# A change to a kernel

A Trainium2 kernel in Tile. Each change is traced through the code before it is run; then its result is given, and at the end why.

## The inputs

From the reference program:

~~~python
D_MODEL = 1024
BATCH = 1
SEQ = 1024
DEPTH = 2
N_MIXERS = 2
N_GLA = (DEPTH + 1) // 2
N_DIFF = DEPTH // 2
GLA_HEADS = 4
GLA_DK = D_MODEL // 2
GLA_DV = D_MODEL
GLA_HK = GLA_DK // GLA_HEADS
GLA_HV = GLA_DV // GLA_HEADS
GLA_GATE_RANK = 16
GLA_TAU = 16.0
GLA_CHUNK = 64
DIFF_HEADS = 8
DIFF_HEAD_DIM = D_MODEL // (2 * DIFF_HEADS)
Q_BLOCK = 128
D_FF = -(-8 * D_MODEL // (3 * 256)) * 256
NORM_EPS = 1e-6
SUBLN_EPS = 1e-5
kernel_name = "hybrid_gla_diffattn_swiglu"
_drawn_inputs = setup_inputs
def setup_inputs(seed: int = 0) -> dict:
    key = jax.random.key(seed)
    ks = jax.random.split(key, 20)
    D = D_MODEL
    def w(k, shape, fan_in):
        return jax.random.normal(k, shape, jnp.float32) * fan_in ** -0.5
    def gain(k, shape):
        return 1.0 + 0.02 * jax.random.normal(k, shape, jnp.float32)
    gla_in_w = 2 * GLA_DK + 2 * GLA_DV
    return {
        "x": jax.random.normal(ks[0], (BATCH, SEQ, D), jnp.float32),
        "gla_w_in": w(ks[1], (N_GLA, D, gla_in_w), D),
        "gla_w_gate_a": w(ks[2], (N_GLA, D, GLA_GATE_RANK), D),
        "gla_w_gate_b": w(ks[3], (N_GLA, GLA_GATE_RANK, GLA_DK), GLA_GATE_RANK),
        "gla_b_gate": 0.1 * jax.random.normal(ks[4], (N_GLA, GLA_DK), jnp.float32),
        "gla_norm": gain(ks[5], (N_GLA, GLA_HV)),
        "gla_w_out": w(ks[6], (N_GLA, GLA_DV, D), GLA_DV),
        "diff_w_in": w(ks[7], (N_DIFF, D, 3 * D), D),
        "diff_lam_q1": 0.1 * jax.random.normal(ks[8], (N_DIFF, DIFF_HEAD_DIM), jnp.float32),
        "diff_lam_k1": 0.1 * jax.random.normal(ks[9], (N_DIFF, DIFF_HEAD_DIM), jnp.float32),
        "diff_lam_q2": 0.1 * jax.random.normal(ks[10], (N_DIFF, DIFF_HEAD_DIM), jnp.float32),
        "diff_lam_k2": 0.1 * jax.random.normal(ks[11], (N_DIFF, DIFF_HEAD_DIM), jnp.float32),
        "diff_norm": gain(ks[12], (N_DIFF, 2 * DIFF_HEAD_DIM)),
        "diff_w_out": w(ks[13], (N_DIFF, D, D), D),
        "norm_mixer": gain(ks[14], (DEPTH, D)),
        "norm_ffn": gain(ks[15], (DEPTH, D)),
        "ffn_w_in": w(ks[16], (DEPTH, D, 2 * D_FF), D),
        "ffn_w_out": w(ks[17], (DEPTH, D_FF, D), D_FF),
        "norm_final": gain(ks[18], (D,)),
    }
def setup_inputs(seed=0):
    import zlib
    import numpy as np
    out = dict(_drawn_inputs(seed))
    spreads = {}
    factors = {'gla_norm': 3.797,
     'diff_lam_k1': 8.0,
     'diff_lam_q2': 8.0,
     'diff_norm': 6.419,
     'norm_ffn': 2.761,
     'norm_final': 2.902}
    for name, (base, spread) in spreads.items():
        noise = np.random.default_rng([zlib.crc32(name.encode()), seed]).standard_normal(out[name].shape)
        drawn = base * np.exp(spread * noise) if base else spread * noise
        out[name] = __import__('jax').numpy.asarray(drawn.astype(out[name].dtype))
    for name, factor in factors.items():
        out[name] = (out[name] * factor).astype(out[name].dtype)
    return out
~~~

## The kernel

This version passes the check below.

~~~python
import math
from contextlib import ExitStack
import concourse.bass as bass
import concourse.tile as tile
from concourse import mybir
from concourse._compat import with_exitstack
F32 = mybir.dt.float32
F32R = mybir.dt.float32r
BF16 = mybir.dt.bfloat16
U8 = mybir.dt.uint8
AF = mybir.ActivationFunctionType
ALU = mybir.AluOpType
AX = mybir.AxisListType
P = 128
S = 1024
D = 1024
KD = D // P
NH = 2
HT = S // NH
GH = 4
CPH = HT // P
DH = 8
DFT = 22
LEVELS = (64, 32, 16, 8, 4, 2, 1)
LAMBDA_INIT = 0.8 - 0.6 * math.exp(-0.3 * 1)
def merge(main, filler):
    if not main:
        return list(filler)
    out, done = [], 0
    n, k = len(main), len(filler)
    for i, f in enumerate(main):
        out.append(f)
        upto = (i + 1) * k // n
        out.extend(filler[done:upto])
        done = upto
    return out
def emit(steps):
    for f in steps:
        f()
@with_exitstack
def trunk_kernel(ctx: ExitStack, tc: tile.TileContext, xT, gin, gv, ga, gb, gout,
                 din, dv, dout, fin, fout, vecs, lamv, outT):
    nc = tc.nc
    mm = nc.tensor.matmul
    const = ctx.enter_context(tc.tile_pool(name="const", bufs=1))
    xpool = ctx.enter_context(tc.tile_pool(name="xpool", bufs=1))
    hpool = ctx.enter_context(tc.tile_pool(name="hpool", bufs=1))
    wpool = ctx.enter_context(tc.tile_pool(name="wpool", bufs=4))
    tmp = ctx.enter_context(tc.tile_pool(name="tmp", bufs=2))
    psA = ctx.enter_context(tc.tile_pool(name="psA", bufs=3, space=bass.MemoryType.PSUM))
    ident = const.tile([P, P], F32, name="ident")
    identb = const.tile([P, P], BF16, name="identb")
    ones = const.tile([P, P], F32, name="ones")
    cmask = const.tile([P, P], BF16, name="cmask")
    vec = const.tile([P, 48], F32, name="vec")
    neglam = const.tile([P, 1], F32, name="neglam")
    gdiff = const.tile([P, 1], F32, name="gdiff")
    eps6 = const.tile([P, 1], F32, name="eps6")
    eps5 = const.tile([P, 1], F32, name="eps5")
    xt = [[xpool.tile([P, HT], F32, name=f"x{k}_{s}") for s in range(NH)] for k in range(KD)]
    for s in range(NH):
        for k in range(KD):
            nc.sync.dma_start(out=xt[k][s], in_=xT[k * P:(k + 1) * P, s * HT:(s + 1) * HT])
    nc.scalar.dma_start(out=vec, in_=vecs)
    nc.vector.memset(ones, 1.0)
    nc.vector.memset(eps6, 1e-6)
    nc.vector.memset(eps5, 1e-5)
    nc.gpsimd.affine_select(out=ident, in_=ones, pattern=[[-1, P]], base=0, channel_multiplier=1,
                            compare_op=ALU.is_equal, fill=0.0)
    nc.vector.tensor_copy(out=identb, in_=ident)
    nc.vector.memset(cmask, 0.0)
    nc.gpsimd.affine_select(out=cmask, in_=cmask, pattern=[[-1, P]], base=0, channel_multiplier=1,
                            compare_op=ALU.is_ge, fill=-1e30)
    dots = const.tile([P, 2], F32, name="dots")
    def lam_consts():
        lamb = tmp.tile([P, HT], F32, name="sq", bufs=2)[:, :256].rearrange("p (a b) -> p a b", a=4)
        nc.scalar.dma_start(out=lamb, in_=lamv.partition_broadcast(P))
        pr = tmp.tile([P, HT], F32, name="sq", bufs=2)[:, :128].rearrange("p (a b) -> p a b", a=2)
        for i in range(2):
            nc.vector.tensor_tensor(out=pr[:, i, :], in0=lamb[:, 2 * i, :], in1=lamb[:, 2 * i + 1, :], op=ALU.mult)
        nc.vector.reduce_sum(out=dots, in_=pr, axis=AX.X)
        nc.scalar.activation(out=dots, in_=dots, func=AF.Exp)
        nc.vector.tensor_tensor(out=neglam, in0=dots[:, 1:2], in1=dots[:, 0:1], op=ALU.subtract)
        nc.vector.tensor_scalar(out=neglam, in0=neglam, scalar1=-LAMBDA_INIT, scalar2=None, op0=ALU.add)
        nc.vector.tensor_scalar(out=gdiff, in0=vec[:, 42:43], scalar1=1.0 - LAMBDA_INIT, scalar2=None,
                                op0=ALU.mult)
    def load_w(src, pool=None):
        raw = wpool.tile([P, 1024], F32, name="wraw", bufs=2)
        pool = pool or wpool
        hi = pool.tile([P, 1024], F32R, name="whi")
        lo = pool.tile([P, 1024], F32R, name="wlo")
        nc.sync.dma_start(out=raw, in_=src)
        nc.scalar.copy(out=hi, in_=raw)
        nc.vector.tensor_tensor(out=lo, in0=raw, in1=hi.bitcast(F32), op=ALU.subtract)
        return hi, lo
    def split(hi, lo, src):
        ins = nc.scalar.copy(out=hi, in_=src)
        nc.vector.tensor_tensor(out=lo, in0=src, in1=hi.bitcast(F32), op=ALU.subtract)
        return ins
    def mm3(ps, ahi, alo, bhi, blo, start, stop):
        mm(ps, ahi, bhi, start=start, stop=False)
        mm(ps, ahi, blo, start=False, stop=False)
        mm(ps, alo, bhi, start=False, stop=stop)
    def rstd_of(sqsum, n, eps, pspool, tag):
        ps = pspool.tile([P, HT], F32, name="ps_n", tag=tag)
        mm(ps, ones, sqsum, start=True, stop=True)
        rs = tmp.tile([P, HT], F32, name="rs", bufs=1)
        t = tmp.tile([P, HT], F32, name="sq", bufs=2)
        nc.scalar.activation(out=rs, in_=ps, func=AF.Ln, scale=1.0 / n, bias=eps6 if eps == 1e-6 else eps5)
        nc.scalar.activation(out=rs, in_=rs, func=AF.Exp, scale=-0.5)
        nc.vector.scalar_tensor_tensor(out=t, in0=ps, scalar=n * eps, in1=rs, op0=ALU.add, op1=ALU.mult)
        nc.vector.scalar_tensor_tensor(out=t, in0=t, scalar=-0.5 / n, in1=rs, op0=ALU.mult, op1=ALU.mult)
        nc.vector.scalar_tensor_tensor(out=rs, in0=t, scalar=1.5, in1=rs, op0=ALU.add, op1=ALU.mult)
        return rs
    def rms_stats(s):
        acc = tmp.tile([P, HT], F32, name="sqacc", bufs=1)
        for k in range(KD):
            if k == 0:
                nc.scalar.activation(out=acc, in_=xt[k][s], func=AF.Square)
            else:
                sq = tmp.tile([P, HT], F32, name="sq", bufs=2)
                nc.scalar.activation(out=sq, in_=xt[k][s], func=AF.Square)
                nc.vector.tensor_tensor(out=acc, in0=acc, in1=sq, op=ALU.add)
        return rstd_of(acc, D, 1e-6, psA, "psA")
    hh = [[None] * NH for _ in range(KD)]
    hl = [[None] * NH for _ in range(KD)]
    def norm_h(gcol, s):
        rs = rms_stats(s)
        for k in range(KD):
            t = tmp.tile([P, HT], F32, name="sq", bufs=2)
            nc.vector.scalar_tensor_tensor(out=t, in0=xt[k][s], scalar=vec[:, gcol + k:gcol + k + 1],
                                           in1=rs, op0=ALU.mult, op1=ALU.mult)
            hh[k][s] = hpool.tile([P, HT], F32R, name=f"hh{k}_{s}")
            hl[k][s] = hpool.tile([P, HT], F32R, name=f"hl{k}_{s}")
            split(hh[k][s], hl[k][s], t)
    def h_of(s):
        return [hh[k][s] for k in range(KD)], [hl[k][s] for k in range(KD)]
    def proj_half(w, s, ps):
        hi, lo = w
        for k in range(KD):
            mm3(ps, hi[:, k * P:(k + 1) * P], lo[:, k * P:(k + 1) * P], hh[k][s], hl[k][s],
                k == 0, k == KD - 1)
    def proj_group(items, s):
        for k in range(KD):
            for (hi, lo), ps in items:
                mm3(ps, hi[:, k * P:(k + 1) * P], lo[:, k * P:(k + 1) * P], hh[k][s], hl[k][s],
                    k == 0, k == KD - 1)
    def out_half(wts, acts, s, m, pool=None):
        ps = psA.tile([P, HT], F32, name="psA") if pool is None else pool.tile([P, HT], F32, name="psF")
        n = len(wts)
        for i, ((hi, lo), (ah, al)) in enumerate(zip(wts, acts)):
            mm3(ps, hi[:, m * P:(m + 1) * P], lo[:, m * P:(m + 1) * P], ah, al, i == 0, i == n - 1)
        nc.vector.tensor_tensor(out=xt[m][s], in0=xt[m][s], in1=ps, op=ALU.add)
    norm_h(0, 0)
    with ExitStack() as pc:
        gp = pc.enter_context(tc.tile_pool(name="gp", bufs=1))
        psB = pc.enter_context(tc.tile_pool(name="psB", bufs=5, space=bass.MemoryType.PSUM))
        spare = {"s": None, "i": 0}
        def work():
            if spare["s"] is None:
                return gp.tile([P, HT], F32, name="u", bufs=6)
            i = spare["i"] = (spare["i"] + 1) % 22
            if i >= 16:
                return gp.tile([P, HT], F32, name="u", bufs=6)
            return hpool.tile([P, HT], F32, name="u", tag=f"h{'hl'[i % 2]}{i // 2}_{spare['s']}")
        gbt = gp.tile([P, 512], F32, name="gbt")
        nc.scalar.dma_start(out=gbt, in_=gb)
        attn = [gp.tile([P, HT], F32, name=f"attn{i}") for i in range(2)]
        g1 = [gp.tile([P, HT], F32, name=f"g1_{s}") for s in range(NH)]
        umat = gp.tile([P, P], F32, name="umat")
        masks = {}
        tl = {}
        def gate1(s):
            w = load_w(ga)
            ps = psA.tile([P, HT], F32, name="psA")
            proj_half(w, s, ps)
            nc.vector.tensor_copy(out=g1[s], in_=ps)
            nc.vector.memset(g1[s][32:33, :], 1.0)
        def build_masks():
            nc.gpsimd.memset(umat, 1.0 / 16.0)
            nc.gpsimd.affine_select(out=umat, in_=umat, pattern=[[1, P]], base=0, channel_multiplier=-1,
                                    compare_op=ALU.is_ge, fill=0.0)
            for a in attn:
                nc.gpsimd.memset(a, 0.0)
            for m in LEVELS + (0,):
                n = 512 if m == 0 else 256
                mf = work()[:, :n]
                nc.gpsimd.memset(mf, 1.0)
                mk = gp.tile([P, n], U8, name=f"mask{m}")
                if m == 0:
                    nc.gpsimd.affine_select(out=mf, in_=mf, pattern=[[0, CPH], [-1, P]], base=0,
                                            channel_multiplier=1, compare_op=ALU.is_equal, fill=0.0)
                else:
                    nb = P // (2 * m)
                    nc.gpsimd.affine_select(out=mf, in_=mf, pattern=[[0, CPH], [-2 * m, nb], [0, m]], base=0,
                                            channel_multiplier=1, compare_op=ALU.is_ge, fill=0.0)
                    nc.gpsimd.affine_select(out=mf, in_=mf, pattern=[[0, CPH], [2 * m, nb], [0, m]],
                                            base=m - 1, channel_multiplier=-1, compare_op=ALU.is_ge, fill=0.0)
                nc.gpsimd.tensor_copy(out=mk, in_=mf)
                masks[m] = mk
        def qk_out(which, u, ps):
            t = gp.tile([P, HT], F32, name=which, bufs=2)
            if which == "q":
                nc.scalar.mul(t, ps, 128 ** -0.5)
            else:
                nc.scalar.copy(out=t, in_=ps)
            tl[which, u] = t
        def norm_late():
            with tc.issue_after(tl["done", GH - 2].ins):
                norm_h(0, 1)
        def qkv_steps(u):
            s, h = divmod(u, GH)
            steps = []
            def qk(which, idx):
                w = load_w(gin[idx])
                ps = psA.tile([P, HT], F32, name="psA")
                proj_half(w, s, ps)
                qk_out(which, u, ps)
            def vstep(t, c):
                if t == 0:
                    c["w"] = [load_w(gv[h, i]) for i in range(2)]
                if t % 2 == 0:
                    c["ps"] = psA.tile([P, HT], F32, name="psA")
                    tl["v", u, t // 2] = gp.tile([P, 2, 256], F32, name=f"v{t // 2}", bufs=2)
                ps = c["ps"][:, (t % 2) * 256:(t % 2 + 1) * 256]
                o = t * P
                for k in range(KD):
                    hi, lo = c["w"][k // 4]
                    j = (k % 4) * 256
                    mm3(ps, hh[k][s][:, o:o + P], hl[k][s][:, o:o + P], hi[:, j:j + 256], lo[:, j:j + 256],
                        k == 0, k == KD - 1)
                if t % 2 == 1:
                    nc.scalar.copy(out=tl["v", u, t // 2].rearrange("p a b -> p (a b)"), in_=c["ps"])
            cv = {}
            if u > 0:
                steps.append(lambda: qk("q", h))
                steps.append(lambda: qk("k", 4 + h))
            for t in range(CPH):
                steps.append(lambda t=t: vstep(t, cv))
            if u == GH:
                steps.insert(0, norm_late)
                steps.append(lambda: gate1(1))
            return steps
        def r_steps(u):
            s, h = divmod(u, GH)
            def rstep(vt):
                w = load_w(gin[8 + 2 * h + vt])
                ps = psA.tile([P, HT], F32, name="psA")
                proj_half(w, s, ps)
                t = gp.tile([P, HT], F32, name=f"sr{vt}")
                nc.scalar.copy(out=t, in_=ps)
                tl["r", u, vt] = t
            return [lambda vt=vt: rstep(vt) for vt in range(2)]
        def unit_steps(u):
            s, h = divmod(u, GH)
            c = {}
            steps = []
            at = attn[u % 2]
            def gate():
                zp = psB.tile([P, HT], F32, name="psB")
                for t in range(CPH):
                    mm(zp[:, t * P:(t + 1) * P], g1[s][:, t * P:(t + 1) * P], gbt[:, h * P:(h + 1) * P],
                       start=True, stop=True)
                e = work()
                nc.scalar.activation(out=e, in_=zp, func=AF.Abs)
                nc.scalar.activation(out=e, in_=e, func=AF.Exp, scale=-1.0)
                nc.scalar.activation(out=e, in_=e, func=AF.Ln, bias=1.0)
                gk = work()
                nc.vector.scalar_tensor_tensor(out=gk, in0=zp, scalar=0.0, in1=e, op0=ALU.min, op1=ALU.subtract)
                bp = psB.tile([P, HT], F32, name="psB")
                for t in range(CPH):
                    mm(bp[:, t * P:(t + 1) * P], gk[:, t * P:(t + 1) * P], umat, start=True, stop=True)
                c["b"] = work()
                nc.scalar.copy(out=c["b"], in_=bp)
            steps.append(gate)
            def level(m):
                q, k, b = tl["q", u], tl["k", u], c["b"]
                v4 = lambda t: t.rearrange("p (n two m) -> p n two m", two=2, m=m)
                bv, qv, kv, av = v4(b), v4(q), v4(k), v4(at)
                n = HT // (2 * m)
                mid = bv[:, :, 0, m - 1:m].broadcast_to([P, n, m])
                L = work()
                Lv = v4(L)
                ps = psB.tile([P, HT], F32, name="psB")
                nc.vector.tensor_tensor(out=Lv[:, :, 1, :], in0=bv[:, :, 1, :], in1=mid, op=ALU.subtract)
                if m > 1:
                    nc.vector.tensor_tensor(out=Lv[:, :, 0, :], in0=mid, in1=bv[:, :, 0, :], op=ALU.subtract)
                    nc.scalar.activation(out=L, in_=L, func=AF.Exp)
                    nc.vector.tensor_tensor(out=Lv[:, :, 0, :], in0=Lv[:, :, 0, :], in1=kv[:, :, 0, :], op=ALU.mult)
                    st = L
                else:
                    nc.scalar.activation(out=Lv[:, :, 1, :], in_=Lv[:, :, 1, :], func=AF.Exp)
                    st = k
                nc.vector.tensor_tensor(out=Lv[:, :, 1, :], in0=Lv[:, :, 1, :], in1=qv[:, :, 1, :], op=ALU.mult)
                nb = n // CPH
                for t in range(CPH):
                    mm(ps[:, t * 64:(t + 1) * 64].rearrange("p (n m) -> p n m", m=m),
                       st[:, t * P:(t + 1) * P], Lv[:, t * nb:(t + 1) * nb, 1, :], start=True, stop=True)
                w = lambda t: t.rearrange("p (n m) -> p n m", m=m)
                nc.vector.copy_predicated(out=av[:, :, 1, :], mask=w(masks[m]), data=w(ps[:, :256]))
            def diag():
                q, k = tl["q", u], tl["k", u]
                ps = psB.tile([P, HT], F32, name="psB")
                for t in range(CPH):
                    sl = slice(t * P, (t + 1) * P)
                    mm(ps[:, sl], k[:, sl], q[:, sl], start=True, stop=True)
                nc.vector.copy_predicated(out=at, mask=masks[0], data=ps)
            def kdec():
                k, b = tl["k", u], c["b"]
                c["n"] = CPH if s == 0 else CPH - 1
                kd = work()
                b3 = b.rearrange("p (c t) -> p c t", t=P)
                nc.vector.tensor_tensor(out=kd.rearrange("p (c t) -> p c t", t=P),
                                        in0=b3[:, :, P - 1:P].broadcast_to([P, CPH, P]), in1=b3, op=ALU.subtract)
                nc.scalar.activation(out=kd, in_=kd, func=AF.Exp)
                nc.vector.tensor_tensor(out=kd, in0=kd, in1=k, op=ALU.mult)
                tp = psB.tile([P, HT], F32, name="psB")
                for t in range(c["n"]):
                    nc.tensor.transpose(tp[:, t * P:(t + 1) * P], kd[:, t * P:(t + 1) * P], ident)
                c["kdT"] = work()
                nc.scalar.copy(out=c["kdT"][:, :c["n"] * P], in_=tp[:, :c["n"] * P])
            def qdec():
                eb = work()
                nc.scalar.activation(out=eb, in_=c["b"], func=AF.Exp)
                c["last"] = gp.tile([P, CPH], F32, name="last", bufs=2)
                nc.vector.tensor_copy(out=c["last"], in_=eb.rearrange("p (c t) -> p c t", t=P)[:, :, P - 1])
                nc.vector.tensor_tensor(out=eb, in0=eb, in1=tl["q", u], op=ALU.mult)
                c["qe"] = eb
            def state():
                kdT, last = c["kdT"], c["last"]
                for t in range(c["n"]):
                    if t % 2 == 0:
                        kv = psB.tile([P, HT], F32, name="psB")
                    cc = s * CPH + t
                    kvp = kv[:, (t % 2) * 256:(t % 2 + 1) * 256]
                    mm(kvp, kdT[:, t * P:(t + 1) * P], tl["v", u, t // 2][:, t % 2, :], start=True, stop=True)
                    if t == CPH - 1:
                        st = gp.tile([P, 256], F32, name=f"sth{h}")
                    else:
                        st = gp.tile([P, 256], F32, name="st", bufs=3)
                    if cc == 0:
                        nc.vector.tensor_copy(out=st, in_=kvp)
                    else:
                        nc.vector.scalar_tensor_tensor(out=st, in0=tl["s", h, cc], scalar=last[:, t:t + 1],
                                                       in1=kvp, op0=ALU.mult, op1=ALU.add)
                    tl["s", h, cc + 1] = st
            def outp(vt):
                ps = psB.tile([P, HT], F32, name="psB")
                vs = slice(vt * P, (vt + 1) * P)
                for t in range(CPH):
                    cc = s * CPH + t
                    sl = slice(t * P, (t + 1) * P)
                    mm(ps[:, sl], tl["v", u, t // 2][:, t % 2, vs], at[:, sl], start=True, stop=cc == 0)
                    if cc > 0:
                        mm(ps[:, sl], tl["s", h, cc][:, vs], c["qe"][:, sl], start=False, stop=True)
                o = work()
                nc.scalar.copy(out=o, in_=ps)
                c["o", vt] = o
            def norm():
                for vt in range(2):
                    nc.scalar.activation(out=tl["r", u, vt], in_=tl["r", u, vt], func=AF.Silu)
                nc.scalar.preload_act_table_set("natural_log_exp_and_others")
                acc = tmp.tile([P, HT], F32, name="sqacc", bufs=1)
                sq = tmp.tile([P, HT], F32, name="sq", bufs=2)
                nc.scalar.activation(out=acc, in_=c["o", 0], func=AF.Square)
                nc.scalar.activation(out=sq, in_=c["o", 1], func=AF.Square)
                nc.vector.tensor_tensor(out=acc, in0=acc, in1=sq, op=ALU.add)
                rs = rstd_of(acc, 256, 1e-6, psB, "psB")
                for vt in range(2):
                    o = c["o", vt]
                    nc.vector.scalar_tensor_tensor(out=o, in0=o, scalar=vec[:, 40 + vt:41 + vt],
                                                   in1=tl["r", u, vt], op0=ALU.mult, op1=ALU.mult)
                    nc.vector.tensor_tensor(out=o, in0=o, in1=rs, op=ALU.mult)
                    oh = gp.tile([P, HT], F32R, name=f"oh{vt}", bufs=1)
                    ol = gp.tile([P, HT], F32R, name=f"ol{vt}", bufs=1)
                    tl["done", u] = split(oh, ol, o)
                    tl["on", u, vt] = (oh, ol)
            steps.append(lambda: level(64))
            steps.append(kdec)
            steps.append(lambda: level(32))
            steps.append(qdec)
            steps.append(lambda: level(16))
            steps.append(state)
            for m in (8, 4, 2, 1):
                steps.append(lambda m=m: level(m))
            steps.append(diag)
            for vt in range(2):
                steps.append(lambda vt=vt: outp(vt))
            steps.append(norm)
            return steps
        def out_steps(u):
            s, h = divmod(u, GH)
            c = {}
            def one(m):
                if m == 0:
                    c["w"] = [load_w(gout[(2 * h + i) * P:(2 * h + i + 1) * P, :]) for i in range(2)]
                out_half(c["w"], [tl["on", u, vt] for vt in range(2)], s, m)
            return [lambda m=m: one(m) for m in range(KD)]
        w0 = [load_w(ga), load_w(gin[0]), load_w(gin[4])]
        pss = [psA.tile([P, HT], F32, name="psA") for _ in range(3)]
        proj_group(list(zip(w0, pss)), 0)
        nc.vector.tensor_copy(out=g1[0], in_=pss[0])
        nc.vector.memset(g1[0][32:33, :], 1.0)
        qk_out("q", 0, pss[1])
        qk_out("k", 0, pss[2])
        build_masks()
        lam_consts()
        emit(qkv_steps(0))
        NU = NH * GH
        for u in range(NU):
            fill = r_steps(u)
            if u > 0:
                fill += out_steps(u - 1)
            if u + 1 < NU:
                fill += qkv_steps(u + 1)
            spare["s"] = {0: 1, 1: 1, 2: 1, 4: 0, 5: 0, 6: 0}.get(u)
            emit(merge(unit_steps(u), fill))
            if u == NU - 2:
                with tc.issue_after(tl["done", u].ins):
                    norm_h(16, 0)
        emit(out_steps(NU - 1))
    def swiglu(layer, gcol, next_norm, first=0):
        with ExitStack() as pc:
            fp = pc.enter_context(tc.tile_pool(name=f"fp{layer}", bufs=2, reuse_waits="tile"))
            psF = pc.enter_context(tc.tile_pool(name=f"psF{layer}", bufs=5, space=bass.MemoryType.PSUM,
                                                reuse_waits="tile"))
            acts = {}
            wts = {}
            def load_in(f):
                wts[f] = (load_w(fin[layer, f]), load_w(fin[layer, DFT + f]))
            def inp(f, s):
                wg, wu = wts[f]
                pg = psA.tile([P, HT], F32, name="psA")
                proj_half(wg, s, pg)
                pu = psA.tile([P, HT], F32, name="psA")
                proj_half(wu, s, pu)
                sg = fp.tile([P, HT], F32, name="sg")
                nc.scalar.activation(out=sg, in_=pg, func=AF.Silu)
                nc.vector.tensor_tensor(out=sg, in0=sg, in1=pu, op=ALU.mult)
                ah = fp.tile([P, HT], F32R, name="ah", bufs=8)
                al = fp.tile([P, HT], F32R, name="al", bufs=8)
                split(ah, al, sg)
                acts[f, s] = (ah, al)
            def load_out(fs, pool):
                return [load_w(fout[layer, f * P:(f + 1) * P, :], pool) for f in fs]
            def outp(w, fs, s):
                for m in range(KD):
                    out_half(w, [acts[f, s] for f in fs], s, m, psF)
            load_in(0)
            load_in(1)
            inp(0, first)
            inp(1, first)
            norm_h(gcol, 1 - first)
            inp(0, 1 - first)
            inp(1, 1 - first)
            NC = DFT // 2
            for c in range(1, NC):
                for f in (2 * c, 2 * c + 1):
                    load_in(f)
                    inp(f, 0)
                    inp(f, 1)
                if c < NC - 1:
                    w = load_out((2 * c - 2, 2 * c - 1), fp)
                    outp(w, (2 * c - 2, 2 * c - 1), 0)
                    outp(w, (2 * c - 2, 2 * c - 1), 1)
            fa, fb = (2 * NC - 4, 2 * NC - 3), (2 * NC - 2, 2 * NC - 1)
            wa = load_out(fa, fp)
            wb = load_out(fb, None)
            outp(wa, fa, 0)
            outp(wb, fb, 0)
            next_norm()
            outp(wa, fa, 1)
            outp(wb, fb, 1)
    swiglu(0, 16, lambda: norm_h(8, 0))
    with ExitStack() as pc:
        ap = pc.enter_context(tc.tile_pool(name="ap", bufs=1, reuse_waits="tile"))
        psS = pc.enter_context(tc.tile_pool(name="psS", bufs=2, space=bass.MemoryType.PSUM, reuse_waits="tile"))
        psC = pc.enter_context(tc.tile_pool(name="psC", bufs=1, space=bass.MemoryType.PSUM, reuse_waits="tile"))
        ql = [[ap.tile([P, HT], F32R, name=f"ql{i}_{m}") for m in range(2)] for i in range(2)]
        for i in range(2):
            for m in range(2):
                nc.gpsimd.memset(ql[i][m][64:128, :].bitcast(F32), 0.0)
        tl = {}
        scale = 64 ** -0.5
        def dproj_steps(n):
            cq, ck, cv = {}, {}, {}
            def qstep(s):
                if "w" not in cq:
                    cq["w"] = load_w(din[n])
                ps = psA.tile([P, HT], F32, name="psA")
                proj_half(cq["w"], s, ps)
                for m in range(2):
                    src = ps[64 * m:64 * m + 64, :]
                    hi = ap.tile([P, HT], F32R, name=f"qh{m}", bufs=2)
                    nc.scalar.copy(out=hi[0:64, :], in_=src)
                    nc.scalar.copy(out=hi[64:128, :], in_=src)
                    nc.vector.tensor_tensor(out=ql[s][m][0:64, :], in0=src, in1=hi[0:64, :].bitcast(F32),
                                            op=ALU.subtract)
                    tl["q", n, s, m] = (hi, ql[s][m])
            def kstep(s):
                if "w" not in ck:
                    ck["w"] = load_w(din[DH + n])
                ps = psA.tile([P, HT], F32, name="psA")
                proj_half(ck["w"], s, ps)
                for m in range(2):
                    src = ps[64 * m:64 * m + 64, :]
                    kk = ap.tile([P, HT], F32R, name=f"kk{m}", bufs=3)
                    nc.scalar.copy(out=kk[0:64, :], in_=src)
                    nc.vector.tensor_tensor(out=kk[64:128, :], in0=src, in1=kk[0:64, :].bitcast(F32),
                                            op=ALU.subtract)
                    tl["k", n, s, m] = kk
            def vstep(t):
                if t == 0:
                    cv["w"] = [load_w(dv[n // 2, i]) for i in range(2)]
                    tl["v", n // 2] = ap.tile([P, 8, 256], F32, name="vd", bufs=1)
                if t % 2 == 0:
                    cv["ps"] = psA.tile([P, HT], F32, name="psA")
                ps = cv["ps"][:, (t % 2) * 256:(t % 2 + 1) * 256]
                s, o = t // CPH, (t % CPH) * P
                for k in range(KD):
                    hi, lo = cv["w"][k // 4]
                    j = (k % 4) * 256
                    mm3(ps, hh[k][s][:, o:o + P], hl[k][s][:, o:o + P], hi[:, j:j + 256], lo[:, j:j + 256],
                        k == 0, k == KD - 1)
                if t % 2 == 1:
                    nc.scalar.copy(out=tl["v", n // 2][:, t - 1:t + 1, :].rearrange("p a b -> p (a b)"),
                                   in_=cv["ps"])
            Q = [lambda s=s: qstep(s) for s in range(NH)]
            K = [lambda s=s: kstep(s) for s in range(NH)]
            V = [lambda t=t: vstep(t) for t in range(8)] if n % 2 == 0 else []
            return Q, K, V
        def att_steps(n, s):
            v = n % 2
            c = {}
            def scores(i):
                W = (i + 1) * P
                o = (i % CPH) * P
                sums = []
                for m in range(2):
                    qh, qlo = tl["q", n, s, m]
                    sp = psS.tile([P, S], F32, name="sp")
                    for b in range((W + HT - 1) // HT):
                        w = min(HT, W - b * HT)
                        kk = tl["k", n, b, m]
                        out = sp[:, b * HT:b * HT + w]
                        lastb = b * HT + w == W
                        mm(out, qh[:, o:o + P], kk[:, :w], start=True, stop=False)
                        mm(out, qlo[:, o:o + P], kk[:, :w], start=False, stop=not lastb)
                        if lastb:
                            mm(sp[:, W - P:W], identb, cmask, start=False, stop=True)
                    mx = ap.tile([P, 1], F32, name="mx", bufs=4)
                    nc.vector.reduce_max(out=mx, in_=sp[:, :W], axis=AX.X)
                    nc.vector.tensor_scalar(out=mx, in0=mx, scalar1=-scale, scalar2=None, op0=ALU.mult)
                    p = ap.tile([P, S], F32, name=f"p{m}", bufs=2 - m)
                    sm = ap.tile([P, 1], F32, name="sm", bufs=6)
                    nc.scalar.activation(out=p[:, :W], in_=sp[:, :W], func=AF.Exp, scale=scale, bias=mx,
                                         accum_out=sm)
                    nc.vector.reciprocal(out=sm, in_=sm)
                    if m == 1:
                        nc.vector.tensor_tensor(out=sm, in0=sm, in1=neglam, op=ALU.mult)
                    c["p", i, m] = p
                    sums.append(sm)
                p0, p1 = c["p", i, 0], c["p", i, 1]
                nc.vector.tensor_scalar(out=p0[:, :W], in0=p0[:, :W], scalar1=sums[0], scalar2=None, op0=ALU.mult)
                nc.vector.scalar_tensor_tensor(out=p0[:, :W], in0=p1[:, :W], scalar=sums[1], in1=p0[:, :W],
                                               op0=ALU.mult, op1=ALU.add)
            def values(i):
                o = (i % CPH) * P
                p0 = c["p", i, 0]
                aT = ap.tile([P, S], F32, name="aT", bufs=1)
                for b0 in range(0, i + 1, 4):
                    nb = min(4, i + 1 - b0)
                    tp = psC.tile([P, HT], F32, name="psC")
                    for j in range(nb):
                        nc.tensor.transpose(tp[:, j * P:(j + 1) * P], p0[:, (b0 + j) * P:(b0 + j + 1) * P], ident)
                    nc.scalar.copy(out=aT[:, b0 * P:(b0 + nb) * P], in_=tp[:, :nb * P])
                op = psC.tile([P, HT], F32, name="psC")
                for j in range(i + 1):
                    mm(op[:, :P], tl["v", n // 2][:, j, v * P:(v + 1) * P], aT[:, j * P:(j + 1) * P],
                       start=j == 0, stop=j == i)
                if o == 0:
                    c["o"] = tmp.tile([P, HT], F32, name="sqacc", bufs=1)
                nc.scalar.copy(out=c["o"][:, o:o + P], in_=op[:, :P])
            def dnorm():
                o = c["o"]
                sq = tmp.tile([P, HT], F32, name="sq", bufs=2)
                nc.scalar.activation(out=sq, in_=o, func=AF.Square)
                rs = rstd_of(sq, 128, 1e-5, psC, "psC")
                nc.vector.scalar_tensor_tensor(out=o, in0=o, scalar=gdiff, in1=rs, op0=ALU.mult, op1=ALU.mult)
                oh = ap.tile([P, HT], F32R, name="doh", bufs=2)
                ol = ap.tile([P, HT], F32R, name="dol", bufs=2)
                split(oh, ol, o)
                tl["on", n, s] = (oh, ol)
            i0 = s * CPH
            st = [lambda: scores(i0)]
            for i in range(i0, i0 + CPH):
                if i + 1 < i0 + CPH:
                    st.append(lambda i=i: scores(i + 1))
                st.append(lambda i=i: values(i))
            st.append(dnorm)
            return st
        def dout_steps(n, s):
            c = wout.setdefault(n, {})
            def one(m):
                if "w" not in c:
                    c["w"] = [load_w(dout[n * P:(n + 1) * P, :])]
                out_half(c["w"], [tl["on", n, s]], s, m)
            return [lambda m=m: one(m) for m in range(KD)]
        wout = {}
        nc.scalar.preload_act_table_set("natural_log_exp_and_others")
        proj = [dproj_steps(n) for n in range(DH)]
        Q, K, V = proj[0]
        emit([Q[0], K[0]] + V[:4])
        norm_h(8, 1)
        for n in range(DH - 1):
            Q, K, V = proj[n]
            dprev = dout_steps(n - 1, 1) if n > 0 else []
            if n > 0:
                emit(V[:4])
            emit(merge(att_steps(n, 0), [Q[1], K[1]] + merge(dprev, V[4:])))
            Q, K, V = proj[n + 1]
            emit(merge(att_steps(n, 1), [Q[0], K[0]] + dout_steps(n, 0)))
        n = DH - 1
        emit([K[1], Q[1]])
        emit(merge(att_steps(n, 1), dout_steps(n - 1, 1)))
        emit(dout_steps(n, 1))
        norm_h(24, 1)
        emit(att_steps(n, 0))
        emit(dout_steps(n, 0))
    def final(s):
        rs = rms_stats(s)
        for k in range(KD):
            nc.vector.scalar_tensor_tensor(out=xt[k][s], in0=xt[k][s], scalar=vec[:, 32 + k:33 + k], in1=rs,
                                           op0=ALU.mult, op1=ALU.mult)
            nc.sync.dma_start(out=outT[k * P:(k + 1) * P, s * HT:(s + 1) * HT], in_=xt[k][s])
    swiglu(1, 24, lambda: final(0), first=1)
    final(1)
def _layout(i):
    import numpy as np
    f = lambda a: np.ascontiguousarray(np.asarray(a))
    def mtiles(w):
        k, m = w.shape
        return f(w.reshape(k // P, P, m // P, P).transpose(2, 1, 0, 3).reshape(m // P, P, (k // P) * P))
    def vtiles(w):
        k, m = w.shape
        return f(w.reshape(2, 4, P, m // 256, 256).transpose(3, 0, 2, 1, 4).reshape(m // 256, 2, P, 1024))
    a = {n: np.asarray(v) for n, v in i.items()}
    gw, dw = a["gla_w_in"][0], a["diff_w_in"][0]
    out = {}
    out["xT"] = f(a["x"][0].T)
    out["gin"] = mtiles(np.concatenate([gw[:, :1024], gw[:, 2048:]], axis=1))
    out["gv"] = vtiles(gw[:, 1024:2048])
    out["ga"] = mtiles(np.pad(a["gla_w_gate_a"][0], ((0, 0), (0, 112))))[0]
    gb = np.zeros((P, 512), np.float32)
    gb[:16] = a["gla_w_gate_b"][0]
    gb[32] = a["gla_b_gate"][0]
    out["gb"] = gb
    out["gout"] = f(a["gla_w_out"][0])
    out["din"] = mtiles(dw[:, :2048])
    out["dv"] = vtiles(dw[:, 2048:])
    out["dout"] = f(a["diff_w_out"][0])
    out["fin"] = f(np.stack([mtiles(a["ffn_w_in"][l]) for l in range(2)]))
    out["fout"] = f(a["ffn_w_out"])
    col = lambda v: v.reshape(-1, P).T
    vecs = np.zeros((P, 48), np.float32)
    for j, v in enumerate((a["norm_mixer"][0], a["norm_mixer"][1], a["norm_ffn"][0], a["norm_ffn"][1],
                           a["norm_final"])):
        vecs[:, 8 * j:8 * j + 8] = col(v)
    vecs[:, 40:42] = col(a["gla_norm"][0])
    vecs[:, 42:43] = col(a["diff_norm"][0])
    out["vecs"] = vecs
    out["lamv"] = f(np.stack([a[n][0] for n in ("diff_lam_q1", "diff_lam_k1", "diff_lam_q2", "diff_lam_k2")]))
    return out
_ORDER = ["xT", "gin", "gv", "ga", "gb", "gout", "din", "dv", "dout", "fin", "fout", "vecs", "lamv"]
def kernel(**inputs):
    import numpy as np
    import concourse.bacc as _bacc
    import concourse.tile as _tile
    from concourse import mybir as _mybir
    from concourse.bass_utils import run_bass_kernel_spmd as _run
    nc = _bacc.Bacc("TRN2", target_bir_lowering=False, num_devices=1)
    lay = _layout(inputs)
    arrays, args = {}, []
    for name in _ORDER:
        a = lay[name]
        arrays[f"in_{name}"] = a
        args.append(nc.dram_tensor(f"in_{name}", a.shape, _mybir.dt.from_np(a.dtype), kind="ExternalInput").ap())
    args.append(nc.dram_tensor("out_0", (D, S), _mybir.dt.float32, kind="ExternalOutput").ap())
    with _tile.TileContext(nc) as tc:
        trunk_kernel(tc, *args)
    r = _run(nc, [arrays], core_ids=[0])
    return np.ascontiguousarray(r.results[0]["out_0"].T)[None]
~~~

## The check

Each version is built for the chip and then run in the instruction-level simulator with its race detector on. The run must end, and the outputs must be finite and agree with the reference within bounds. A version can fail by a data race, a semaphore race, a deadlock, NaN or inf, wrong values, a read of memory that it has not written, or a refusal by the build. The simulator fills memory that was never written with NaN and refuses most reads of bytes that still belong to an earlier tile. Tile gives a tile its slot at its first write; tiles of one tag take their slots in the order in which the code first writes them, while other ready work may be reordered; a deadlock over slots is found when the kernel is built.

## Change 1, to the kernel above

~~~diff
--- before.py
+++ after.py
@@ -47,7 +47,6 @@
     hpool = ctx.enter_context(tc.tile_pool(name="hpool", bufs=1))
     wpool = ctx.enter_context(tc.tile_pool(name="wpool", bufs=4))
     tmp = ctx.enter_context(tc.tile_pool(name="tmp", bufs=2))
-    psA = ctx.enter_context(tc.tile_pool(name="psA", bufs=3, space=bass.MemoryType.PSUM))
     ident = const.tile([P, P], F32, name="ident")
     identb = const.tile([P, P], BF16, name="identb")
     ones = const.tile([P, P], F32, name="ones")
@@ -101,6 +100,9 @@
         mm(ps, ahi, bhi, start=start, stop=False)
         mm(ps, ahi, blo, start=False, stop=False)
         mm(ps, alo, bhi, start=False, stop=stop)
+    gemm_ps = {}
+    def exp_ln_table():
+        return tc.keep_in_program_order(nc.scalar.preload_act_table_set("natural_log_exp_and_others"))
     def rstd_of(sqsum, n, eps, pspool, tag):
         ps = pspool.tile([P, HT], F32, name="ps_n", tag=tag)
         mm(ps, ones, sqsum, start=True, stop=True)
@@ -121,7 +123,7 @@
                 sq = tmp.tile([P, HT], F32, name="sq", bufs=2)
                 nc.scalar.activation(out=sq, in_=xt[k][s], func=AF.Square)
                 nc.vector.tensor_tensor(out=acc, in0=acc, in1=sq, op=ALU.add)
-        return rstd_of(acc, D, 1e-6, psA, "psA")
+        return rstd_of(acc, D, 1e-6, gemm_ps["pool"], "psA")
     hh = [[None] * NH for _ in range(KD)]
     hl = [[None] * NH for _ in range(KD)]
     def norm_h(gcol, s):
@@ -146,22 +148,26 @@
                 mm3(ps, hi[:, k * P:(k + 1) * P], lo[:, k * P:(k + 1) * P], hh[k][s], hl[k][s],
                     k == 0, k == KD - 1)
     def out_half(wts, acts, s, m, pool=None):
-        ps = psA.tile([P, HT], F32, name="psA") if pool is None else pool.tile([P, HT], F32, name="psF")
+        pool = pool or gemm_ps["pool"]
+        ps = pool.tile([P, HT], F32, name="psA")
         n = len(wts)
         for i, ((hi, lo), (ah, al)) in enumerate(zip(wts, acts)):
             mm3(ps, hi[:, m * P:(m + 1) * P], lo[:, m * P:(m + 1) * P], ah, al, i == 0, i == n - 1)
         nc.vector.tensor_tensor(out=xt[m][s], in0=xt[m][s], in1=ps, op=ALU.add)
-    norm_h(0, 0)
     with ExitStack() as pc:
         gp = pc.enter_context(tc.tile_pool(name="gp", bufs=1))
+        psA = pc.enter_context(tc.tile_pool(name="psA", bufs=3, space=bass.MemoryType.PSUM))
         psB = pc.enter_context(tc.tile_pool(name="psB", bufs=5, space=bass.MemoryType.PSUM))
+        gemm_ps["pool"] = psA
+        with tc.issue_after(nc.scalar.preload_act_table_set("natural_log_exp_and_others").ins):
+            norm_h(0, 0)
         spare = {"s": None, "i": 0}
         def work():
             if spare["s"] is None:
-                return gp.tile([P, HT], F32, name="u", bufs=6)
+                return gp.tile([P, HT], F32, name="u", bufs=5)
             i = spare["i"] = (spare["i"] + 1) % 22
             if i >= 16:
-                return gp.tile([P, HT], F32, name="u", bufs=6)
+                return gp.tile([P, HT], F32, name="u", bufs=5)
             return hpool.tile([P, HT], F32, name="u", tag=f"h{'hl'[i % 2]}{i // 2}_{spare['s']}")
         gbt = gp.tile([P, 512], F32, name="gbt")
         nc.scalar.dma_start(out=gbt, in_=gb)
@@ -238,8 +244,7 @@
             for t in range(CPH):
                 steps.append(lambda t=t: vstep(t, cv))
             if u == GH:
-                steps.insert(0, norm_late)
-                steps.append(lambda: gate1(1))
+                steps = [norm_late, lambda: gate1(1)] + steps
             return steps
         def r_steps(u):
             s, h = divmod(u, GH)
@@ -270,11 +275,11 @@
                 bp = psB.tile([P, HT], F32, name="psB")
                 for t in range(CPH):
                     mm(bp[:, t * P:(t + 1) * P], gk[:, t * P:(t + 1) * P], umat, start=True, stop=True)
-                c["b"] = work()
-                nc.scalar.copy(out=c["b"], in_=bp)
-            steps.append(gate)
+                tl["b", u] = gp.tile([P, HT], F32, name="b", bufs=2)
+                nc.scalar.copy(out=tl["b", u], in_=bp)
+            tl["gate", u] = gate
             def level(m):
-                q, k, b = tl["q", u], tl["k", u], c["b"]
+                q, k, b = tl["q", u], tl["k", u], tl["b", u]
                 v4 = lambda t: t.rearrange("p (n two m) -> p n two m", two=2, m=m)
                 bv, qv, kv, av = v4(b), v4(q), v4(k), v4(at)
                 n = HT // (2 * m)
@@ -306,7 +311,7 @@
                     mm(ps[:, sl], k[:, sl], q[:, sl], start=True, stop=True)
                 nc.vector.copy_predicated(out=at, mask=masks[0], data=ps)
             def kdec():
-                k, b = tl["k", u], c["b"]
+                k, b = tl["k", u], tl["b", u]
                 c["n"] = CPH if s == 0 else CPH - 1
                 kd = work()
                 b3 = b.rearrange("p (c t) -> p c t", t=P)
@@ -321,7 +326,7 @@
                 nc.scalar.copy(out=c["kdT"][:, :c["n"] * P], in_=tp[:, :c["n"] * P])
             def qdec():
                 eb = work()
-                nc.scalar.activation(out=eb, in_=c["b"], func=AF.Exp)
+                nc.scalar.activation(out=eb, in_=tl["b", u], func=AF.Exp)
                 c["last"] = gp.tile([P, CPH], F32, name="last", bufs=2)
                 nc.vector.tensor_copy(out=c["last"], in_=eb.rearrange("p (c t) -> p c t", t=P)[:, :, P - 1])
                 nc.vector.tensor_tensor(out=eb, in0=eb, in1=tl["q", u], op=ALU.mult)
@@ -359,7 +364,9 @@
             def norm():
                 for vt in range(2):
                     nc.scalar.activation(out=tl["r", u, vt], in_=tl["r", u, vt], func=AF.Silu)
-                nc.scalar.preload_act_table_set("natural_log_exp_and_others")
+                with tc.issue_after(exp_ln_table().ins):
+                    norm2()
+            def norm2():
                 acc = tmp.tile([P, HT], F32, name="sqacc", bufs=1)
                 sq = tmp.tile([P, HT], F32, name="sq", bufs=2)
                 nc.scalar.activation(out=acc, in_=c["o", 0], func=AF.Square)
@@ -407,6 +414,8 @@
         lam_consts()
         emit(qkv_steps(0))
         NU = NH * GH
+        units = [unit_steps(0)]
+        tl["gate", 0]()
         for u in range(NU):
             fill = r_steps(u)
             if u > 0:
@@ -414,16 +423,26 @@
             if u + 1 < NU:
                 fill += qkv_steps(u + 1)
             spare["s"] = {0: 1, 1: 1, 2: 1, 4: 0, 5: 0, 6: 0}.get(u)
-            emit(merge(unit_steps(u), fill))
+            st = units[u]
+            if u + 1 < NU:
+                units.append(unit_steps(u + 1))
+                if u + 1 == GH:
+                    fill.append(tl["gate", u + 1])
+                else:
+                    st = st[:7] + [tl["gate", u + 1]] + st[7:]
+            emit(merge(st, fill))
             if u == NU - 2:
                 with tc.issue_after(tl["done", u].ins):
                     norm_h(16, 0)
         emit(out_steps(NU - 1))
-    def swiglu(layer, gcol, next_norm, first=0):
+    def swiglu(layer, gcol, next_norm, first=0, post=None):
         with ExitStack() as pc:
             fp = pc.enter_context(tc.tile_pool(name=f"fp{layer}", bufs=2, reuse_waits="tile"))
             psF = pc.enter_context(tc.tile_pool(name=f"psF{layer}", bufs=5, space=bass.MemoryType.PSUM,
                                                 reuse_waits="tile"))
+            psA = pc.enter_context(tc.tile_pool(name=f"psA{layer}", bufs=3, space=bass.MemoryType.PSUM,
+                                                reuse_waits="tile"))
+            gemm_ps["pool"] = psA
             acts = {}
             wts = {}
             def load_in(f):
@@ -463,19 +482,25 @@
                     w = load_out((2 * c - 2, 2 * c - 1), fp)
                     outp(w, (2 * c - 2, 2 * c - 1), 0)
                     outp(w, (2 * c - 2, 2 * c - 1), 1)
+            pre = exp_ln_table()
             fa, fb = (2 * NC - 4, 2 * NC - 3), (2 * NC - 2, 2 * NC - 1)
             wa = load_out(fa, fp)
             wb = load_out(fb, None)
             outp(wa, fa, 0)
             outp(wb, fb, 0)
-            next_norm()
+            with tc.issue_after(pre.ins):
+                next_norm()
             outp(wa, fa, 1)
             outp(wb, fb, 1)
+            if post is not None:
+                post()
     swiglu(0, 16, lambda: norm_h(8, 0))
     with ExitStack() as pc:
         ap = pc.enter_context(tc.tile_pool(name="ap", bufs=1, reuse_waits="tile"))
         psS = pc.enter_context(tc.tile_pool(name="psS", bufs=2, space=bass.MemoryType.PSUM, reuse_waits="tile"))
         psC = pc.enter_context(tc.tile_pool(name="psC", bufs=1, space=bass.MemoryType.PSUM, reuse_waits="tile"))
+        psA = pc.enter_context(tc.tile_pool(name="psD", bufs=2, space=bass.MemoryType.PSUM, reuse_waits="tile"))
+        gemm_ps["pool"] = psA
         ql = [[ap.tile([P, HT], F32R, name=f"ql{i}_{m}") for m in range(2)] for i in range(2)]
         for i in range(2):
             for m in range(2):
@@ -574,15 +599,14 @@
                     for j in range(nb):
                         nc.tensor.transpose(tp[:, j * P:(j + 1) * P], p0[:, (b0 + j) * P:(b0 + j + 1) * P], ident)
                     nc.scalar.copy(out=aT[:, b0 * P:(b0 + nb) * P], in_=tp[:, :nb * P])
-                op = psC.tile([P, HT], F32, name="psC")
+                if o == 0:
+                    c["op"] = psC.tile([P, HT], F32, name="psO")
                 for j in range(i + 1):
-                    mm(op[:, :P], tl["v", n // 2][:, j, v * P:(v + 1) * P], aT[:, j * P:(j + 1) * P],
+                    mm(c["op"][:, o:o + P], tl["v", n // 2][:, j, v * P:(v + 1) * P], aT[:, j * P:(j + 1) * P],
                        start=j == 0, stop=j == i)
-                if o == 0:
-                    c["o"] = tmp.tile([P, HT], F32, name="sqacc", bufs=1)
-                nc.scalar.copy(out=c["o"][:, o:o + P], in_=op[:, :P])
             def dnorm():
-                o = c["o"]
+                o = tmp.tile([P, HT], F32, name="sqacc", bufs=1)
+                nc.scalar.copy(out=o, in_=c["op"])
                 sq = tmp.tile([P, HT], F32, name="sq", bufs=2)
                 nc.scalar.activation(out=sq, in_=o, func=AF.Square)
                 rs = rstd_of(sq, 128, 1e-5, psC, "psC")
@@ -607,7 +631,6 @@
                 out_half(c["w"], [tl["on", n, s]], s, m)
             return [lambda m=m: one(m) for m in range(KD)]
         wout = {}
-        nc.scalar.preload_act_table_set("natural_log_exp_and_others")
         proj = [dproj_steps(n) for n in range(DH)]
         Q, K, V = proj[0]
         emit([Q[0], K[0]] + V[:4])
@@ -615,9 +638,11 @@
         for n in range(DH - 1):
             Q, K, V = proj[n]
             dprev = dout_steps(n - 1, 1) if n > 0 else []
-            if n > 0:
-                emit(V[:4])
-            emit(merge(att_steps(n, 0), [Q[1], K[1]] + merge(dprev, V[4:])))
+            if n > 0 and V:
+                emit([Q[1], K[1]] + V[:4])
+                emit(merge(att_steps(n, 0), merge(dprev, V[4:])))
+            else:
+                emit(merge(att_steps(n, 0), [Q[1], K[1]] + merge(dprev, V[4:])))
             Q, K, V = proj[n + 1]
             emit(merge(att_steps(n, 1), [Q[0], K[0]] + dout_steps(n, 0)))
         n = DH - 1
@@ -633,8 +658,7 @@
             nc.vector.scalar_tensor_tensor(out=xt[k][s], in0=xt[k][s], scalar=vec[:, 32 + k:33 + k], in1=rs,
                                            op0=ALU.mult, op1=ALU.mult)
             nc.sync.dma_start(out=outT[k * P:(k + 1) * P, s * HT:(s + 1) * HT], in_=xt[k][s])
-    swiglu(1, 24, lambda: final(0), first=1)
-    final(1)
+    swiglu(1, 24, lambda: final(0), first=1, post=lambda: final(1))
 def _layout(i):
     import numpy as np
     f = lambda a: np.ascontiguousarray(np.asarray(a))
~~~

### Trace

1. The diff, hunk by hunk.
- The outer `psA` pool goes; `gemm_ps` and `exp_ln_table` arrive; `rms_stats` and `out_half` take `gemm_ps["pool"]`, tag "psA".
- `norm_h(0, 0)` moves inside the first block, after `psA` (3) and `psB` (5) open.
- Tag "u" drops from 6 to 5 slots; tag "b" (2 slots) replaces `c["b"]`.
- `norm_late` and `gate1(1)` go first for unit 4.
- The gate leaves the unit's steps and is called one unit earlier.
- `norm` splits around a table load.
- `swiglu` gets a 3-bank `psA`, an ordered table load and `post`.
- Attention gets "psD" (2) and tag "psO"; `values` writes slices of one bank; `dnorm` copies it out.
- Even n above 0 issues `Q[1], K[1]` before `V[:4]`.

2. PSUM banks, 8 of 2 KiB per partition. GLA: 3 + 5 = 8. Each swiglu: psF 5 + psA 3 = 8; `out_half` now names its tile "psA" inside psF, which is that pool's only tag, 5 slots. Attention: `sp` is [P, 1024] F32, 4 KiB, 2 banks × 2 = 4; psC 1, psO 1; psD 2: total 8.

3. Is any pool used after it closes, or before it exists? `gemm_ps["pool"]` is set right after each pool opens. `norm_h(16, 0)` runs inside GLA; `norm_h(8, 0)` inside swiglu 0; `norm_h(8, 1)` and `norm_h(24, 1)` in attention. `final(1)` would have come after swiglu 1's pools close, but `post()` runs it within the `with`. The `psA` inside `swiglu` is local; GLA closures have all run before attention rebinds the name.

4. SBUF in bytes per partition, since the sum is close. const: 512+256+512+256+192 and five 32-byte columns = 1888. xpool 32768, hpool 65536, wpool 8192+16384+16384 = 40960, tmp 8192. Subtotal 149344. gp: u 10240, b 4096, gbt 2048, attn 4096, g1 4096, umat 512, masks 7×256+512 = 2304, q and k 8192, v 8192, sr 4096, last 64, sth 4096, st 3072, oh/ol 8192 = 63296. The sum is 212640. The Trainium skill gives 224 KiB less 16 KiB of descriptor scratch, about 212,800 usable. It fits by about 200 bytes; the previous version had 2048 more spare.

5. Who writes `tl["b", u]` before `level` reads it? `tl["gate", 0]()` runs before the loop, after `build_masks` (umat), the gbt load and `g1[0]`. At u=0, `st[:7]` is level 64, kdec, level 32, qdec, level 16, state, level 8; then gate 1. At u=3 gate 4 is the last filler, after `gate1(1)` near the head of `qkv_steps(4)` wrote `g1[1]`. `merge` ends with `upto = k`, so it is emitted before unit 4. At u=6 gate 7 is spliced in; u=7 has none. With 2 slots, b(u+1) takes the slot of b(u-1), whose readers were emitted earlier.

6. Can five "u" slots lock at u=3 or 7, where `spare["s"]` is None? First-write order: L64, kd, kdT, L32, eb, L16, L8, L4, L2, L1, o0, o1, and at u=3 e and gk follow the norm. On allocating L16, kdT and eb are held: 3 live. At outp, eb, o0 and o1: 3. In spare units the six consecutive "u" picks (i = 16 to 21) could include e and gk beside eb: again below 5. Each wait falls on a tile whose last reader was emitted earlier.

7. Do borrowed hpool tags collide with h? Gates at u=0 to 2 borrow `_1` tags, all before `norm_late` in u=3. Gates at u=4 and 6 borrow `_0` tags, before `norm_h(16, 0)`. The last projections that read half 0 are in u=3 (`r_steps(3)`). `norm_late` needs `tl["done", 2]`, set in `norm2` of unit 2.

8. Does `keep_in_program_order` close a cycle? Its body is unseen, but its name asks that earlier ScalarE work be placed before the load. That is harmless if the emitted order itself needs no later work. GLA fillers run in sequence: out weights 2, then q, k, then v 2, within 4 wpool slots. At swiglu's `pre`, acts 18 to 21 in both halves fill exactly 8 "ah" slots, and the next outp, emitted later, is not needed by anything before `pre`. `load_in(0)` and `load_in(1)` take 4 weight slots. No earlier instruction waits on a later one. The Silu calls of the last chunk precede `pre`; only copies and the norms follow.

9. Attention weights at n=2: att(1,1) fills with q2, k2 and dout 1: 3 slots. V then needs 2, making 5 against 4. Formerly Q[1], which frees q2, came after `V[:4]`. With psD at 2, V01 and V23 could hold both banks and block Q[1]; does the new version lock there? `emit([Q[1], K[1]] + V[:4])` frees q2 and k2 first, leaving dout 1, v0, v1. At n=0, q, k, v0, v1 make exactly 4, and `V[:4]` completes on them. Odd n: `V` is empty, so 3 weights.

10. Buffers for the early Q[1]: `ql[1]` and qh's slot were last read by att(1,1), emitted before. For K[1], kk's 3 slots hold (1,0), (1,1), (2,0); the fourth takes that of (1,0). The single `vd` slot is free, as att(1,1) was its last reader. During `merge(dprev, V[4:])` one psD bank is held by V and the other passes through `out_half`.

11. psO: values(0) writes columns 0–127, the last trip of four 384–511. Each group's start clears bits over the whole bank. Could that lose a sum? The Trainium skill's PSUM page says bits, not data, are cleared, and matmuls complete in program order; each group ends (`stop=j == i`) before the next begins, so closed slices keep their data. `dnorm` copies all 512 written columns into `sqacc` on ScalarE, a legal PSUM reader. The next unit's first write of the single psO slot follows that copy, emitted earlier. `sq` is then taken from `o`, and `rstd_of` uses the separate psC bank.

12. Table loads: the attention preload is gone, and swiglu 0's `pre` precedes it with no Silu between. By the skill's ScalarE page the compiler back end puts a load before any activation that needs one, so a moved preload alters cost, not values. `norm_h(0, 0)` reads eps6, ones and vec, all written earlier in the text.

13. Weighing: no step leads to a fault. The tightest places are the SBUF margin of about 200 bytes and the exact 8 banks. The riskiest new access is the four-group psO bank, closed by consecutive groups and the copy in `dnorm`; the riskiest wait, V's fifth weight slot, is closed by `emit([Q[1], K[1]] + V[:4])`. The forecast is a pass, with residual doubt over the space margin and the unseen ordering helper.

Verdict before the run: it passes the check (chance of passing: 82 in 100).

### Result

The version passed the check.

## Why change 1 passed

A near version deadlocked:

~~~text
DeadlockException: Deadlock detected!
Tile whi_10566 (needed by I-10569, InstTensorCopy from kernel.py::92) is waiting for a slot of tag 'whi' (without tag= or offset=, a tile's tag is its name) of pool 'wpool' (bufs=4); all of that tag's slots are held by whi_10260, whi_10328, whi_10381, whi_10560.
Tile wraw_11124 (needed by I-11127, InstDMACopy from kernel.py::91) is waiting for a slot of tag 'wraw' (without tag= or offset=, a tile's tag is its name) of pool 'wpool' (bufs=2); all of that tag's slots are held by wraw_10565, wraw_11056.
[cut]
~~~

From that version to this one:

~~~diff
--- before.py
+++ after.py
@@ -245,6 +245,5 @@
                 steps.append(lambda t=t: vstep(t, cv))
             if u == GH:
-                steps.insert(0, norm_late)
-                steps.append(lambda: gate1(1))
+                steps = [norm_late, lambda: gate1(1)] + steps
             return steps
         def r_steps(u):
@@ -428,5 +427,8 @@
             if u + 1 < NU:
                 units.append(unit_steps(u + 1))
-                st = st[:7] + [tl["gate", u + 1]] + st[7:]
+                if u + 1 == GH:
+                    fill.append(tl["gate", u + 1])
+                else:
+                    st = st[:7] + [tl["gate", u + 1]] + st[7:]
             emit(merge(st, fill))
             if u == NU - 2:
@@ -637,7 +639,9 @@
             Q, K, V = proj[n]
             dprev = dout_steps(n - 1, 1) if n > 0 else []
-            if n > 0:
-                emit(V[:4])
-            emit(merge(att_steps(n, 0), [Q[1], K[1]] + merge(dprev, V[4:])))
+            if n > 0 and V:
+                emit([Q[1], K[1]] + V[:4])
+                emit(merge(att_steps(n, 0), merge(dprev, V[4:])))
+            else:
+                emit(merge(att_steps(n, 0), [Q[1], K[1]] + merge(dprev, V[4:])))
             Q, K, V = proj[n + 1]
             emit(merge(att_steps(n, 1), [Q[0], K[0]] + dout_steps(n, 0)))
~~~

The place most easily broken is even n above 0 in attention. At n=2 the preceding `merge(att_steps(n, 1), [Q[0], K[0]] + dout_steps(n, 0))` leaves three weights live: q2, k2 and dout 1. `vstep(0)` loads two more, five against the four slots of tag 'whi'.

The line that keeps it right is `emit([Q[1], K[1]] + V[:4])`: the last uses of q2 and k2 precede the V loads, so at most dout 1, v0 and v1 remain.

The near version emitted `V[:4]` first. Its message fits: `whi_10560` is held while `whi_10566` waits, six ids apart, the six that one `load_w` makes (three tiles, three instructions), as two back-to-back loads give. The message does not name them, but the gaps do. Counting tiles and instructions in that merge, the `Q[0]` step (39) and `scores(5)` (29) put k2 68 ids after q2, the `K[0]` step (37) and `values(4)` (16) put dout 1 53 after k2, and the rest of the merge puts v0 179 after dout 1. So `whi_10260`, `whi_10328`, `whi_10381` are q2, k2 and dout 1, and `whi_10560` and `whi_10566` are v0 and v1; the gaps are the same at n=4 and 6, and n=2 comes first. Running Q[1] early would free q2, but its "psA" tile comes third in its tag, after the two V tiles, and psD has 2 banks.

The deciding rule, tiles of one tag first written in code order, is in the statement of the check. The original kernel also put `V[:4]` first; its psA with `bufs=3` likely left Q[1] a third bank.

The trace in hindsight. Step 9 decided it: it counted five weights against four, asked whether two psD banks could block Q[1], and closed on `emit([Q[1], K[1]] + V[:4])`; the lock it asked about, with `V[:4]` first, is the near version's deadlock. Recounted: SBUF 149344 + 63296 = 212640, about 200 below the usable space; PSUM 8 banks in each phase; 8 "ah" slots. The pass settles the open doubts for this check: the space margin and the ordering helper `keep_in_program_order`. Step 8 rested on that helper's name, its body being unprinted. The pass says nothing about a chip.

To carry over. When a change cuts a PSUM pool from 3 banks to 2, recount at each weight load how many tiles of the tag are live, and check that the step freeing one is not queued behind PSUM tiles that wait on that load.
